# A change to a kernel

A Trainium2 kernel in raw Bass. Each change is traced through the code before it is run; then its result is given, and at the end why.

## The inputs

From the reference program:

~~~python
D_MODEL = 1024
BATCH = 1
SEQ = 1024
DEPTH = 1
ROPE_THETA = 10000.0
EPS = 1e-6
Q_BLOCK = 128
MLA_HEADS = 4
MLA_Q_RANK = 256
MLA_KV_RANK = 256
MLA_NOPE_DIM = 128
MLA_ROPE_DIM = 64
MLA_V_DIM = 128
DIFF_HEADS = 4
DIFF_QK_DIM = 64
DIFF_V_DIM = 2 * DIFF_QK_DIM
MIX_WIDTH = MLA_HEADS * MLA_V_DIM + DIFF_HEADS * DIFF_V_DIM
IN_SPLITS = (MLA_Q_RANK, MLA_KV_RANK, MLA_ROPE_DIM,
             DIFF_HEADS * 2 * DIFF_QK_DIM, DIFF_HEADS * 2 * DIFF_QK_DIM, DIFF_HEADS * DIFF_V_DIM)
IN_COLS = sum(IN_SPLITS)
N_GROUPS = 4
EXPERTS_PER_GROUP = 8
N_EXPERTS = N_GROUPS * EXPERTS_PER_GROUP
TOP_K = 2
D_EXPERT = 512
MOE_BLOCK = 128
CHUNK = 64
N_MIXERS = 2
CONV_WIDTH = 3
N_HEADS = 16
HEAD_DIM = D_MODEL // N_HEADS
LEFT_CHUNKS = 8
BAND = (LEFT_CHUNKS + 1) * CHUNK
MAX_REL_DIST = 256
N_REL = 2 * MAX_REL_DIST + 1
D_FF = (((8 * D_MODEL + 2) // 3 + 255) // 256) * 256
N_CONV_LAYERS = (DEPTH + N_MIXERS - 1) // N_MIXERS
N_ATTN_LAYERS = DEPTH // N_MIXERS
N_ADA = 6
def setup_inputs(seed=0):
    out = dict(first_inputs(seed))
    for name, value in second_inputs(seed + 1).items():
        if name != "x":
            out[name + "_2"] = value
    return out
def setup_inputs(seed=0):
    import zlib
    import numpy as np
    out = dict(_drawn_inputs(seed))
    spreads = {}
    factors = {'norm1_g': 8.0,
     'q_a_norm_g': 8.0,
     'w_q_up': 2.856,
     'kv_a_norm_g': 8.0,
     'lambda_q1': 8.0,
     'lambda_k1': 2.744,
     'lambda_q2': 200.0,
     'lambda_k2': 2.971,
     'subln_g': 8.0,
     'norm2_g': 4.373,
     'b_router_group': 8.0,
     'b_router_expert': 8.0,
     'norm_gains_2': 3.707}
    for name, (base, spread) in spreads.items():
        noise = np.random.default_rng([zlib.crc32(name.encode()), seed]).standard_normal(out[name].shape)
        drawn = base * np.exp(spread * noise) if base else spread * noise
        out[name] = __import__('jax').numpy.asarray(drawn.astype(out[name].dtype))
    for name, factor in factors.items():
        out[name] = (out[name] * factor).astype(out[name].dtype)
    return out
~~~

## The kernel

This version passes the check below. Parts that the changes do not touch are left out, as marked.

~~~python
from contextlib import ExitStack
import numpy as np
import concourse.bass as bass
from concourse import mybir
ALU = mybir.AluOpType
ACT = mybir.ActivationFunctionType
F32 = mybir.dt.float32
F32R = mybir.dt.float32r
U32 = mybir.dt.uint32
AX_X = mybir.AxisListType.X
ds = bass.ds
P = 128
T = 1024
D = 1024
NT = T // P
KD = D // P
HALF = 512
EPS = 1e-6
QR, KVR, NOPE, ROPE, VD = 256, 256, 128, 64, 128
# ... lines 20 to 42 left out
def sems(nc, g, names):
    made = [nc.alloc_semaphore(n) for n in names.split()]
    g.sems += made
    return made
def sum_columns(pe, out, acc, ones):
# ... lines 48 to 50 left out
def sum_rows(pe, out, acc, ones):
# ... lines 52 to 55 left out
def load_piece(eng, job, k, row, done):
    w, b, cond, section, at = job
# ... lines 58 to 62 left out
def add_piece(dve, job, k, row, acc, step):
    cond = job[2]
    if k == 0:
        o = dve.tensor_scalar(acc, row, cond[:, 0:1], None, ALU.mult)
    elif k < KD:
        o = dve.scalar_tensor_tensor(out=acc, in0=row, scalar=cond[:, k:k + 1], in1=acc, op0=ALU.mult, op1=ALU.add)
    else:
        o = dve.tensor_tensor(acc[0:1, :], acc[0:1, :], row[0:1, :], ALU.add)
    o.then_inc(step, 1)
PIECE = KD + 1
# ... lines 73 to 75 left out
def three_passes(pe, out, stat, mov, start, stop):
    for n, (i, j) in enumerate(((0, 0), (1, 0), (0, 1))):
        o = pe.matmul(out, stat[i], mov[j], start=start and n == 0, stop=stop and n == 2)
    return o
# ... lines 80 to 87 left out
def diff_attention(nc, g, a, h_t, h_at):
# ... lines 89 to 94 left out
    with ExitStack() as ctx:
# ... lines 96 to 110 left out
        x_in = (x_in0, x_in1, x_in2, x_in3, x_in4, x_in5, x_in6, x_in7)
        sec_in = (sec_in0, sec_in1, sec_in2, sec_in3, sec_in4, sec_in5, sec_in6, sec_in7)
        def sb(name, shape, dt=F32):
            return ctx.enter_context(nc.sbuf_tensor("ad_" + name, shape, dt))
# ... lines 115 to 118 left out
        raw, rot = [spare[:, j, :] for j in range(3)], spare[:, 3, :]
# ... lines 120 to 123 left out
        qt = [[x[:, j, :] for j in range(2)] for x in (even, odd)]
        kt = [[x[:, 2 + j, :] for j in range(2)] for x in (even, odd)]
# ... lines 126 to 138 left out
        ps = ctx.enter_context(nc.psum_tensor("ad_ps", [P, 2, T], F32))
        ptr = ctx.enter_context(nc.psum_tensor("ad_ptr", [P, NT, P], F32))
        po = ctx.enter_context(nc.psum_tensor("ad_po", [P, HALF], F32))
        pj = ctx.enter_context(nc.psum_tensor("ad_pj", [P, HALF], F32))
# ... lines 143 to 151 left out
        acc = nc.alloc_sbuf_tensor_at("m_acc", [P, 2, D], F32, offset=e0_at)
# ... lines 153 to 168 left out
        for j, group in enumerate(col_rows):
            at = 0
            for name, _, n in group:
                g.col[name] = g.vcol[:, j, at:at + n]
                at += n
# ... lines 174 to 176 left out
        halves = (slice(0, HALF), slice(HALF, T))
        def quad(s):
# ... lines 179 to 184 stand in the diff
            else:
                eng.wait_ge(proj, 2 * (c - LAT) + 2)
        with nc.Block(no_gpsimd_drain=True) as block:
# ... lines 188 to 196 left out
            def _(sp):
                def load(c):
                    if c >= 2:
                        sp.wait_ge(w_low, 2 * (c - 2) + 2)
                    c0 = 4 * P if c < LAT else col0[(c - LAT) % 3] + ((c - LAT) // 3) * P
# ... lines 202 to 221 left out
                for j, group in enumerate(col_rows):
                    at = 0
# ... lines 224 to 259 left out
            def _(pe):
# ... lines 261 to 275 left out
                def section(i):
                    pe.wait_ge(part, KD * (i + 1))
                    sum_columns(pe, pcol[:, i * KD:(i + 1) * KD], acc[:, i, :], g.ones).then_inc(pcol_done, 1)
                def latents():
# ... lines 280 to 282 left out
                    for k in range(KD):
                        pe.wait_ge(lw_low, k + 1)
                        pe.wait_ge(h_low, k + 1)
                        for c in range(4):
                            for hf in range(2):
                                to = (ps[:, c, halves[hf]] if c < 2 else pss[:, halves[hf]] if c == 2 else (pj, po)[hf][:])
# ... lines 289 to 292 left out
                def shared_latent():
                    pe.wait_ge(lat_raw, 1)
                    for hf in range(2):
                        for k in range(KD):
                            if hf == 0 and k % 4 == 0:
                                pe.wait_ge(w_low, k // 4 + 1)
                            o = three_passes(pe, ps[0:ROPE, 0, halves[hf]], [v[:, k, 0:ROPE] for v in w], [v[:, k, halves[hf]] for v in h_t],
# ... lines 300 to 303 left out
                            pe.wait_ge(lat_raw, 3)
                            sum_squares(0)
# ... lines 306 to 317 stand in the diff
                            between()
                    o.then_inc(proj, 1)
# ... lines 320 to 393 left out
            def _(act):
                def w_leading(c, p):
# ... lines 396 to 404 left out
                    part, m = slice(4 * p, 4 * p + 4), width(c)
                    act.activation(w[0][:, part, 0:m], raw_w[:, c % 2, part, 0:m], ACT.Copy).then_inc(w_high, 1)
# ... lines 407 to 413 left out
                def evict(c, hf):
                    n, j = c // 3, c % 3
                    act.wait_ge(proj, 2 * c + hf + 1)
                    if n and j < 2:
# ... lines 418 to 424 stand in the diff
                        act.wait_ge(lat_out, 32)
                    act.activation((qt, kt)[j][n % 2][0], raw[j], ACT.Copy).then_inc(qk_high, 1)
# ... lines 427 to 552 left out
            def _(dve):
# ... lines 554 to 558 left out
                def w_rest_part(c, p):
                    if c >= CHUNKS:
                        return
                    part, m = slice(4 * p, 4 * p + 4), width(c)
# ... lines 563 to 770 left out
def mla_attention(nc, g, a, finished, jobs):
    scale = float(QH) ** -0.5
    STEPS = HEADS * NT
    FIRST = (("pe", 0), ("pe", 1), ("q", 0), ("q", 1), ("v", 0), ("v", 1), ("k", 0), ("k", 1))
# ... lines 775 to 783 left out
    place = {job: n for n, job in enumerate(order)}
    def lows(n):
        return sum(1 for job in order[:n] if job[0] in "qkt")
    with ExitStack() as ctx:
# ... lines 788 to 792 left out
        def sb(name, shape, dt=F32):
            return ctx.enter_context(nc.sbuf_tensor("am_" + name, shape, dt))
# ... lines 795 to 797 left out
        acc = sb("macc", [P, D])
        pieces = PIECE * len(jobs)
        w = [sb(f"w{j}", [P, 2, QH + KVH], F32R) for j in range(2)]
        qraw = sb("qraw", [ROPE, T])
        rot = sb("rot", [ROPE, T])
        vraw = sb("vraw", [P, T])
        shared = nc.alloc_sbuf_tensor_at("am_qk0", [P, 4, T], F32R, offset=g.dmix_at)
        qt = [[shared[:, j, :] for j in range(2)], [sb(f"qt{j}", [P, T], F32R) for j in range(2)]]
        kt = [[shared[:, 2 + j, :] for j in range(2)], [sb(f"kt{j}", [P, T], F32R) for j in range(2)]]
# ... lines 807 to 815 left out
        ps = ctx.enter_context(nc.psum_tensor("am_ps", [P, 2, T], F32))
        ptr = ctx.enter_context(nc.psum_tensor("am_ptr", [P, NT, P], F32))
        po = ctx.enter_context(nc.psum_tensor("am_po", [P, HALF], F32))
        pj = ctx.enter_context(nc.psum_tensor("am_pj", [P, HALF], F32))
# ... lines 820 to 825 stand in the diff
            @block.gpsimd
            def _(pool):
                nc.clear_and_free_semaphores(finished)
                for t in range(2):
                    load_piece(pool, jobs[0], t, rows[t], part_in[t])
                for t in range(pieces):
                    i, k = t // PIECE, t % PIECE
                    cond, row = jobs[i][2], rows[t % 2]
                    pool.wait_ge(part_in[t % 2], 16 * (t // 2 + 1))
                    if t:
                        pool.wait_ge(step, t)
# ... lines 837 to 855 left out
            def _(sp):
# ... lines 857 to 877 left out
                for h in range(HEADS):
                    sp.dma_start(g.dmix[:, h, :], g.o_dram[h]).then_inc(g.o_in[h], 16)
# ... lines 880 to 895 stand in the diff
                    pj_free(place["t", h, hf])
                    pe.wait_ge(pj_out, place["v", h, 1] + 1)
                    for n in range(4):
                        o = pe.transpose(pj[:, n * P:(n + 1) * P], vraw[:, hf * HALF + n * P:hf * HALF + (n + 1) * P], g.ident[:])
                    o.then_inc(proj, 1)
                def ahead(job, h):
                    if job is None:
                        return
                    kind, hf = job
                    if kind == "t":
# ... lines 906 to 963 left out
            def _(act):
                def w_leading(n):
                    if n == 0:
                        act.wait_ge(g.mla_in, 32)
                    else:
                        act.wait_ge(w_in, 32 * n)
                        act.wait_ge(proj, place["k", n - 1, 1] + 1)
                    act.activation(w[0][:], raw_w[:], ACT.Copy).then_inc(w_high, 1)
                def evict(kind, n, hf):
                    at = place[kind, n, hf]
                    act.wait_ge(proj, at + 1)
# ... lines 975 to 991 stand in the diff
                        return
                    kind, hf = job
                    n = h if kind == "t" else h + 1
                    if n < HEADS:
                        evict(kind, n, hf)
                def pe_leading(n):
                    act.wait_ge(roped, n + 1)
                    act.activation(qpe[n % 2][0:ROPE, :], qraw[:], ACT.Copy).then_inc(pe_high, 1)
# ... lines 1000 to 1044 left out
            def _(dve):
                def w_rest(n):
                    dve.wait_ge(w_high, n + 1)
                    dve.tensor_tensor(w[1][:], raw_w[:], w[0][:].bitcast(F32), ALU.subtract).then_inc(w_low, 1)
                def rest(kind, n, hf):
                    dve.wait_ge(pj_out, place[kind, n, hf] + 1)
                    if kind == "t":
# ... lines 1052 to 1058 stand in the diff
                    kind, hf = job
                    n = h if kind == "t" else h + 1
                    if n < HEADS:
                        rest(kind, n, hf)
                def by_angles(n):
                    dve.wait_ge(swapped, 32 * (n + 1))
                    dve.tensor_tensor(qraw[:], qraw[:], g.cs[0:ROPE, 0, :], ALU.mult).then_inc(cos_done, 1)
                    dve.tensor_tensor(rot[:], rot[:], g.cs[0:ROPE, 1, :], ALU.mult).then_inc(sin_done, 1)
                def rope_sum(n):
                    dve.wait_ge(cos_done, n + 1)
                    dve.wait_ge(sin_done, n + 1)
                    dve.tensor_tensor(qraw[:], qraw[:], rot[:], ALU.add).then_inc(roped, 1)
# ... lines 1071 to 1125 left out
def attention_out(nc, g, a, mix_b, consts, load_router, w_in, b_in, jobs):
    with ExitStack() as ctx:
# ... lines 1128 to 1133 left out
        row_in, x_in, x_out = (row_in0, row_in1, row_in2), (x_in0, x_in1, x_in2), (x_out0, x_out1, x_out2)
        h_out, part_in, raw_in = (h_out0, h_out1), (part_in0, part_in1), (raw_in0, raw_in1)
        def sb(name, shape, dt=F32):
            return ctx.enter_context(nc.sbuf_tensor("po_" + name, shape, dt))
        wr, br = consts[0:2]
        raw, dmix = g.raw, g.dmix
# ... lines 1140 to 1149 left out
        acc = sb("macc", [P, 2, D])
# ... lines 1151 to 1157 left out
        halves = (slice(0, HALF), slice(HALF, D))
        def bank(n):
            return n if n < 4 else n % 2
# ... lines 1161 to 1476 left out
    def sb(name, shape):
        return where.enter_context(nc.sbuf_tensor("r_" + name, shape, F32, side="right"))
# ... lines 1479 to 1491 left out
        step, ex, prefix, done, gated, spread, table, known, listed, owners, owned = sems(nc, g, "r_step r_ex r_prefix r_done r_gated r_spread r_table r_known r_listed "
                                                                                             "r_owners r_owned")
        def sb(name, shape, dt=F32):
            return ctx.enter_context(nc.sbuf_tensor("r_" + name, shape, dt))
# ... lines 1496 to 1668 left out
def experts(nc, g, a, finished, ahead):
    PIECES, RAW, CUT = 12, E_RAW, 6
    with ExitStack() as ctx:
# ... lines 1672 to 1675 left out
        y_out, got, raw_in, idx_ready = (y_out0, y_out1), g.e_got, g.e_raw_in, g.e_idx_ready
        def sb(name, shape, dt=F32):
            return ctx.enter_context(nc.sbuf_tensor("e_" + name, shape, dt))
        raw, idx, xg = g.e_raw, g.e_idx, g.e_xg
# ... lines 1680 to 1682 left out
        at = sb("at", [P, FE])
# ... lines 1684 to 1688 left out
        py = ctx.enter_context(nc.psum_tensor("e_py", [P, D], F32))
# ... lines 1690 to 1692 left out
        y_rows = g.y_dram.rearrange("(n p) d -> n p d", p=P)
# ... lines 1694 to 1701 left out
        with nc.Block(no_gpsimd_drain=True) as block:
# ... lines 1703 to 1802 left out
            def _(dve):
# ... lines 1804 to 1823 left out
                def step(j, b, r):
# ... lines 1825 to 1856 left out
            def _(act):
# ... lines 1858 to 1877 left out
                def step(j, b):
# ... lines 1879 to 1913 left out
                store_y(2 * m, 0)
                store_y(2 * m + 1, 1)
# ... lines 1916 to 1922 stand in the diff
                 "asked raw_in0 raw_in1 raw_in2 high low used c_out u_done t1 t2 t3 freed y_high y_low halo "
                 "part_in0 part_in1 step sec_ps sec_out")
        (sums, col_out, ab, x_out, rows_in0, rows_in1, rows_in2, rows_in3, first, added, x_sq, x_root, x_inv, normed, n_sq,
         n_root, n_inv, unit_done, turned, full_done, h_high, h_low,
         asked, raw_in0, raw_in1, raw_in2, high, low, used, c_out, u_done, t1, t2, t3, freed, y_high, y_low, halo,
         part_in0, part_in1, step, sec_ps, sec_out) = sems(nc, g, " ".join("s_" + s for s in names.split()))
        raw_in, part_in = (raw_in0, raw_in1, raw_in2), (part_in0, part_in1)
# ... lines 1930 to 1935 stand in the diff
        cc = sb("cc", [P, T])
        full = nc.alloc_sbuf_tensor_at("s_full", [P, 2, HALF], F32, offset=full_at)
        u = sb("u", [P, T + 2])
        t = nc.alloc_sbuf_tensor_at("s_t", [P, 2, T], F32, offset=g.gate_at)
        ss = sb("ss", [P, 6, NT])
        ps = [ctx.enter_context(nc.psum_tensor(f"s_ps{i}", [P, 1, T], F32)) for i in range(3)]
        pm = ctx.enter_context(nc.psum_tensor("s_pm", [P, D], F32))
        pieces = PIECE * len(jobs)
        to = [(g.gate2[:, 0, :], True), (g.mod2[:, 1, 0:KD], False), (g.mod2[:, 1, KD:], False), (g.gate2[:, 1, :], True)]
# ... lines 1945 to 1947 left out
        halves = (slice(0, HALF), slice(HALF, T))
        def unit(n):
# ... lines 1950 to 1955 left out
        with nc.Block(no_gpsimd_drain=True) as block:
            @block.sync
            def _(sp):
                sp.wait_ge(rows_in[0], 32)
                for j, s in enumerate(order):
                    sp.dma_start(raw[:, j], w_v[:, :, s, 0:P]).then_inc(raw_in[j], 16)
# ... lines 1962 to 1964 left out
                with sp.Fori(1, KD) as f:
                    for j, s in enumerate(order):
# ... lines 1967 to 1972 stand in the diff
                for n in range(NT):
                    if n >= 4:
# ... lines 1975 to 1980 left out
                for t in range(2):
                    load_piece(pool, jobs[0], t, parts[:, t, :], part_in[t])
                for t in range(2, pieces):
                    pool.wait_ge(step, t - 1)
                    load_piece(pool, jobs[t // PIECE], t % PIECE, parts[:, t % 2, :], part_in[t % 2])
            @block.tensor
            def _(pe):
# ... lines 1988 to 2006 left out
                def product(f, j, h):
                    pe.wait_ge(low, 3 * f + j + 4)
                    if j == 0:
                        pe.wait_ge(c_out, f + 1)
                    elif j == 1:
# ... lines 2012 to 2014 left out
                    for k in range(KD):
                        o = three_passes(pe, ps[j][:, 0, halves[h]], [x[:, j, k, :] for x in w], [x[:, k, halves[h]] for x in h_t],
                                         k == 0, k == KD - 1)
                    if h == 1:
                        o.then_inc(used, 1)
                def section(i):
                    pe.wait_ge(step, PIECE * (i + 1))
                    if i:
                        pe.wait_ge(sec_out, i)
                    (sum_rows if to[i][1] else sum_columns)(pe, pm, acc, g.ones).then_inc(sec_ps, 1)
                pe.sem_inc(used, 3)
                pe.wait_ge(acc_in, 48)
                for i in range(2):
                    sum_columns(pe, ps[2][:, 0, i * KD:(i + 1) * KD], parts[:, i, :], g.ones).then_inc(sums, 1)
# ... lines 2029 to 2031 left out
                pe.wait_ge(low, 6)
# ... lines 2033 to 2043 left out
                for j in range(3):
                    for k in range(4, KD):
# ... lines 2046 to 2056 stand in the diff
                def leading(f, j):
                    act.wait_ge(raw_in[j], 16 * f + 16)
                    act.wait_ge(used, 3 * f + j + 1)
                    act.activation(w[0][:, j], raw[:, j], ACT.Copy).then_inc(high, 1)
# ... lines 2061 to 2096 left out
                def section(i):
                    act.wait_ge(sec_ps, i + 1)
                    act.activation(to[i][0], pm[:, 0:(D if to[i][1] else KD)], ACT.Copy).then_inc(sec_out, 1)
# ... lines 2100 to 2130 left out
                scaled(7)
                for c in range(KD, 2 * KD):
# ... lines 2133 to 2139 stand in the diff
            def _(dve):
                dve.sem_inc(low, 3)
# ... lines 2142 to 2145 left out
                def rest(f, j):
                    dve.wait_ge(high, 3 * f + j + 1)
                    dve.tensor_tensor(w[1][:, j], raw[:, j], w[0][:, j].bitcast(F32), ALU.subtract).then_inc(low, 1)
                def add(n):
                    dve.wait_ge(rows_in[n % 4], 32 * (n // 4 + 1))
                    if n == 0:
                        dve.wait_ge(x_in, 16)
# ... lines 2153 to 2166 left out
                def split(c):
                    half, k = c // KD, c % KD
                    dve.wait_ge(full_done, c + 1)
                    dve.tensor_copy(h_t[0][:, k, halves[half]], full[:, c % 2, :]).then_inc(h_high, 1)
                    dve.wait_ge(h_high, c + 1)
                    dve.tensor_tensor(h_t[1][:, k, halves[half]], full[:, c % 2, :], h_t[0][:, k, halves[half]].bitcast(F32),
                                      ALU.subtract).then_inc(h_low, 1)
                def add_part(t):
                    i, k = t // PIECE, t % PIECE
                    dve.wait_ge(part_in[t % 2], 16 * (t // 2 + 1))
                    if t:
                        dve.wait_ge(step, t)
                    if k == 0 and i:
# ... lines 2180 to 2192 stand in the diff
                    dve.scalar_tensor_tensor(out=t[:, 1, :], in0=u[:, 1:T + 1], scalar=cw[:, ds(KD + f, 1)],
                                             in1=t[:, 0, :], op0=ALU.mult, op1=ALU.add).then_inc(t2, 1)
# ... lines 2195 to 2218 stand in the diff
                dve.tensor_copy(g.b_col[:], g.mod2[:, 0, 0:8]).then_inc(ab, 1)
                add(0)
# ... lines 2221 to 2249 left out
                inverse(7)
                for c in range(KD, 2 * KD):
# ... lines 2252 to 2258 stand in the diff
    N1 = N0 + 7 * NS
    NH = NT // 2
    KH = KD // 2
    with ExitStack() as ctx:
        names = ("raw_in0 raw_in1 raw_in2 raw_in3 gain_in gg o_high o_low xr_in0 xr_in1 xr_in2 xr_in3 xs_out0 xs_out1 xs_out2 xs_out3 "
                 "done squared rooted inv scaled added xsq xroot xinv unit_done turned h_done ab "
                 "w_in0 w_in1 high low used b_high b_low t_made silu p1_out u2_done c11_done x_done u3_done c22_done c12_done c21_done "
                 "s_made s11 s12 acted")
        (raw_in0, raw_in1, raw_in2, raw_in3, gain_in, gg, o_high, o_low, xr_in0, xr_in1, xr_in2, xr_in3, xs_out0, xs_out1, xs_out2, xs_out3,
         done, squared, rooted, inv, scaled, added, xsq, xroot, xinv, unit_done, turned, h_done, ab,
         w_in0, w_in1, high, low, used, b_high, b_low, t_made, silu, p1_out, u2_done, c11_done, x_done, u3_done, c22_done, c12_done, c21_done,
         s_made, s11, s12, acted) = sems(nc, g, " ".join("w_" + s for s in names.split()))
# ... lines 2271 to 2273 left out
        raw_in, xr_in, xs_out = (raw_in0, raw_in1, raw_in2, raw_in3), (xr_in0, xr_in1, xr_in2, xr_in3), (xs_out0, xs_out1, xs_out2, xs_out3)
        w_in, a_out, d_in, a_in = (w_in0, w_in1), (a_out0, a_out1), (d_in0, d_in1), (a_in0, a_in1, a_in2, a_in3)
        def at(name, shape, offset, dt=F32):
            return nc.alloc_sbuf_tensor_at("w_" + name, shape, dt, offset=offset)
        o_at = []
        wo = []
        for j in range(2):
            o_at.append(nc.sbuf_base)
            wo.append(ctx.enter_context(nc.sbuf_tensor(f"w_out{j}", [P, KD, D], F32R)))
        e_at = nc.sbuf_base
        term = ctx.enter_context(nc.sbuf_tensor("w_term", [P, D], F32))
        xr01 = ctx.enter_context(nc.sbuf_tensor("w_xr", [P, 2, D], F32))
        unit = ctx.enter_context(nc.sbuf_tensor("w_unit", [P, D], F32))
        ring = [ctx.enter_context(nc.sbuf_tensor(f"w_ring{j}", [P, 7, KH, P], F32R)) for j in range(2)]
# ... lines 2288 to 2293 stand in the diff
        gr = g.gate2[:, 0, :]
        h = at("h", [P, KD, T], y_at[0])
        of = [at(f"o_full{j}", [P, KD, D], o_at[j]) for j in range(2)]
# ... lines 2297 to 2302 left out
        B11, B21 = pair_of(y_t[1], lo_half), pair_of(y_t[1], hi_half)
# ... lines 2304 to 2312 left out
        a_t = [[y_t[1][:, 4 + c, lo_half] for c in range(4)], [y_t[1][:, 4 + c, hi_half] for c in range(4)]]
# ... lines 2314 to 2317 left out
        rows = at("rows", [P, NT, D], y_at[0])
        ps = ctx.enter_context(nc.psum_tensor("w_ps", [P, 8, HALF], F32))
        w_up = a["ffn_w_gate_up_2"][0].rearrange("(k p) (s n) -> p s k n", p=P, s=2)
        w_down = a["ffn_w_down_2"][0].rearrange("(f p) n -> f p n", p=P)
# ... lines 2322 to 2327 stand in the diff
            return (7 * b + q) % 8
        def slot(n):
            return (n + 6) % 7
        def operand(n):
            if n < N0 or n >= N1:
                m = n if n < N0 else n - N1
                return raw[:, (m // 4) % 2, m % 2, back if m % 4 >= 2 else front, :]
            i, q = (n - N0) // 7, (n - N0) % 7
            return strassen_operand(i % 2, q)
        def strassen_operand(b, q):
            if q in (0, 1, 6):
                return raw[:, b, q // 6, front if q == 0 else back, :]
            return s_tmp[{3: 0, 2: 1, 4: 2, 5: 3}[q]]
        d_banks = ((2, 4), (4, 6), (6, 8), (0, 2))
# ... lines 2342 to 2352 stand in the diff
                    for u in range(2):
                        sp.dma_start(raw[:, b, u], w_up[:, u, :, ds(f * P, P)]).then_inc(w_in[b], 16)
                sp.wait_ge(o_low, KD)
# ... lines 2356 to 2364 left out
                for s in range(2, 4):
                    sp.wait_ge(low, 4 * (s - 1))
# ... lines 2367 to 2439 left out
            def _(pe):
# ... lines 2441 to 2510 left out
                for hh in range(2):
                    for f in range(KF):
# ... lines 2513 to 2515 left out
                        for m in range(NH):
                            if f == 0:
# ... lines 2518 to 2521 left out
                                elif m >= 2:
                                    pe.wait_ge(acted, KF + m - 1)
                            for c in range(2):
                                o = three_passes(pe, ps[:, d_banks[m][0] + c, :], [v[t % 4][:, m * P:(m + 1) * P] for v in a_t],
                                                 [v[t % 2][:, c * HALF:(c + 1) * HALF] for v in d_w], f == 0, f == KF - 1)
                            if f == KF - 1 and m < NH - 1:
                                o.then_inc(down, 1)
                        o.then_inc(d_used, 1)
# ... lines 2530 to 2537 stand in the diff
                        act.wait_ge(gg, 1)
# ... lines 2539 to 2542 left out
                    act.activation(unit[:].rearrange("p (c n) -> p c n", c=2), tile_ps(n), ACT.Square, accum_out=ss[:, 0, n:n + 1]).then_inc(squared, 1)
                    act.wait_ge(squared, n + 1)
                    act.activation(ss[:, 1, n:n + 1], ss[:, 0, n:n + 1], ACT.Sqrt, bias=g.eps[:], scale=1.0 / D).then_inc(rooted, 1)
                def x_square(n):
# ... lines 2547 to 2549 left out
                    to = tile_ps(n) if n else unit[:].rearrange("p (c n) -> p c n", c=2)
                    act.activation(to, xr[n % 4].rearrange("p (c n) -> p c n", c=2), ACT.Square, accum_out=ss[:, 3, n:n + 1]).then_inc(xsq, 1)
# ... lines 2552 to 2590 left out
                def pair(i, b, r):
# ... lines 2592 to 2597 left out
                    for q in range(2, 6):
                        next_leading(i + 1, 1 - b, q)
# ... lines 2600 to 2605 stand in the diff
                act.wait_ge(w_in[1], 32)
                for n in range(4, 7):
# ... lines 2608 to 2729 left out
                    out_square(1, m)
            @block.vector
# ... lines 2732 to 2738 stand in the diff
                    dve.wait_ge(inv, n + 1)
                    dve.scalar_tensor_tensor(out=term[:].rearrange("p (c n) -> p c n", c=2), in0=tile_ps(n), scalar=ss[:, 2, n:n + 1],
                                             in1=gr.rearrange("p (c n) -> p c n", c=2), op0=ALU.mult, op1=ALU.mult).then_inc(scaled, 1)
                    dve.wait_ge(scaled, n + 1)
                    dve.wait_ge(xr_in[n % 4], 16 * (n // 4 + 1))
                    dve.tensor_tensor(xr[n % 4], xr[n % 4], term[:], ALU.add).then_inc(added, 1)
# ... lines 2745 to 2747 left out
                def rest(n, to, src):
                    dve.wait_ge(high, n + 1)
                    dve.tensor_tensor(ring[1][:, to], src, ring[0][:, to].bitcast(F32), ALU.subtract).then_inc(low, 1)
# ... lines 2751 to 2806 left out
                dve.scalar_tensor_tensor(out=g.a_col[:], in0=g.mod2[:, 1, 8:16], scalar=1.0, in1=g.col["g2"], op0=ALU.add, op1=ALU.mult)
                dve.tensor_copy(g.b_col[:], g.mod2[:, 1, 0:8]).then_inc(ab, 1)
# ... lines 2809 to 2815 stand in the diff
                evict(0)
                evict(1)
# ... lines 2818 to 2935 left out
def build(nc, a, out, stop=None):
    g = Program()
    with ExitStack() as ctx:
        g.sems = []
        def sb(name, shape, dt=F32):
            return ctx.enter_context(nc.sbuf_tensor(name, shape, dt))
        g.ident = sb("ident", [P, P])
        g.ones = sb("ones", [P, P])
# ... lines 2944 to 2962 left out
        g.y_dram = nc.dram_tensor("y_rows", [Y_BLOCKS * P, D], F32, kind="Internal").ap()
        def pair(where, name, chunks):
            return [where.enter_context(nc.sbuf_tensor(f"{name}{j}", [P, chunks, T], F32R)) for j in range(2)]
        first_sections = [(a["w_ada"], a["b_ada"], g.cond[:, 0, :], 2 + n, n) for n in range(4)]
        second_sections = [(a["ada_w_2"], a["ada_b_2"], g.cond[:, 1, :], n, 4 + n) for n in range(6)]
        mixed = ExitStack()
        with ExitStack() as early:
            g.cs = early.enter_context(nc.sbuf_tensor("cos_sin", [P, 2, T], F32, side="right"))
            g.lat, g.lat_at = [], []
            for j in range(2):
                g.lat.append(early.enter_context(nc.sbuf_tensor(f"lat{j}", [P, 4, T], F32R, side="right")))
# ... lines 2974 to 2977 left out
            with ExitStack() as hidden:
                h_t, h_at = [], []
                for j in range(2):
                    h_t.append(hidden.enter_context(nc.sbuf_tensor(f"h1_{j}", [P, KD, T], F32R, side="right")))
                    h_at.append(nc.sbuf_top)
                diff_attention(nc, g, a, h_t, h_at)
            g.mix_a = [mixed.enter_context(nc.sbuf_tensor(f"mix_a{j}", [P, HEADS, T], F32R)) for j in range(2)]
            g.raw = mixed.enter_context(nc.sbuf_tensor("raw_rows", [P, 2, D], F32))
            g.dmix_at = nc.sbuf_base
            g.dmix = mixed.enter_context(nc.sbuf_tensor("dmix", [P, HEADS, T], F32))
            g.raw_in = [nc.alloc_semaphore(f"raw_in{k}") for k in range(2)]
            g.o_in = [nc.alloc_semaphore(f"o_in{h}") for h in range(HEADS)]
# ... lines 2990 to 2993 left out
        with ExitStack() as first:
            g.gate = first.enter_context(nc.sbuf_tensor("gate", [P, 2, D], F32, side="right"))
            g.gate_at = nc.sbuf_top
            mix_b = [mixed.enter_context(nc.sbuf_tensor(f"mix_b{j}", [P, HEADS, T], F32R)) for j in range(2)]
# ... lines 2998 to 3005 left out
            g.gate2 = ctx.enter_context(nc.sbuf_tensor("gate2", [P, 2, D], F32))
            held = ExitStack()
            parts = held.enter_context(nc.sbuf_tensor("section_rows", [P, 2, D], F32))
            fg_at = nc.sbuf_base
            acc = held.enter_context(nc.sbuf_tensor("section_sum", [P, D], F32))
            fg = nc.alloc_sbuf_tensor_at("final_gain", [P, D], F32, offset=fg_at)
            expert_in = ExitStack()
            g.e_raw = expert_in.enter_context(nc.sbuf_tensor("e_raw", [P, E_RAW, 2, FE], F32))
            g.e_idx = [expert_in.enter_context(nc.sbuf_tensor(f"e_idx{b}", [P, 1], U32)) for b in range(2)]
            g.e_xg = [expert_in.enter_context(nc.sbuf_tensor(f"e_xg{b}", [P, D], F32)) for b in range(2)]
            g.e_raw_in = [nc.alloc_semaphore(f"e_raw_in{r}") for r in range(E_RAW)]
            g.e_got = [nc.alloc_semaphore(f"e_got{b}") for b in range(2)]
            g.e_idx_ready = nc.alloc_semaphore("e_idx_ready")
# ... lines 3019 to 3024 left out
            x2_in, acc_in = sems(nc, g, "x2_in column_parts_in")
            def ahead(sp):
                sp.dma_start(g.x[:], g.x_dram.rearrange("(n p) d -> p n d", p=P)).then_inc(x2_in, 16)
                for i in range(2):
                    sp.dma_start(parts[:, i, :], g.acc_dram[4 + i]).then_inc(acc_in, 16)
                sp.dma_start(fg[:], a["final_norm_g"].partition_broadcast(P)).then_inc(acc_in, 16)
            with expert_in:
                experts(nc, g, a, finished, ahead)
            h_t, h_at = [], []
            for j in range(2):
                h_at.append(nc.sbuf_base)
                h_t.append(hidden.enter_context(nc.sbuf_tensor(f"h2_{j}", [P, KD, T], F32R)))
            room = nc.alloc_sbuf_tensor_at("h2_room", [P, KD, T], F32, offset=h_at[1])
            with x2:
                x_at = nc.sbuf_top
                y_rows = x2.enter_context(nc.sbuf_tensor("y_pairs", [P, 4, 2, D], F32, side="right"))
# ... lines 3041 to 3049 stand in the diff
    ang = inv.astype(np.float32)[:, None] * np.arange(T, dtype=np.float32)[None, :]
# ... lines 3051 to 3084 left out
~~~

## The check

Each version is built for the chip and then run in the instruction-level simulator with its race detector on. The run must end, and the outputs must be finite and agree with the reference within bounds. A version can fail by a data race, a semaphore race, a deadlock, NaN or inf, wrong values, a read of memory that it has not written, or a refusal by the build. The simulator fills memory that was never written with NaN and refuses most reads of bytes that still belong to an earlier tile.

## Change 1, to the kernel above

~~~diff
--- before.py
+++ after.py
@@ -179,6 +179,8 @@
             return slice((s % 4) * P, (s % 4 + 1) * P)
         def width(c):
             return ROPE if c == LAT - 1 else P
+        def projected(c, hf):
+            return (po if c < 3 and hf else pj)[:]
         def chunk_done(eng, c):
             if c < LAT:
                 eng.wait_ge(kproj, 1)
@@ -306,12 +308,14 @@
                     o.then_inc(kproj, 1)
                     sum_squares(1)
                 def project(c, hf, between=None):
-                    if 2 * c + hf:
+                    if c >= 3:
                         pe.wait_ge(pj_out, 2 * c + hf)
+                    elif c:
+                        pe.wait_ge(pj_out, 2 * c + hf - 1)
                     for k in range(KD):
                         if hf == 0 and k % 4 == 0:
                             pe.wait_ge(w_low, 2 * (LAT + c) + k // 4 + 1)
-                        o = three_passes(pe, pj[:], [x[:, k, :] for x in w], [x[:, k, halves[hf]] for x in h_t], k == 0, k == KD - 1)
+                        o = three_passes(pe, projected(c, hf), [x[:, k, :] for x in w], [x[:, k, halves[hf]] for x in h_t], k == 0, k == KD - 1)
                         if hf == 1 and k == 3:
                             o.then_inc(w_used, 1)
                         if k == 3 and between is not None:
@@ -418,7 +422,7 @@
                         act.wait_ge(qk_ready, 2 * (n - 1) + j + 1)
                     if n and j == 2:
                         act.wait_ge(vturned, n)
-                    act.activation(raw[j][:, halves[hf]], pj[:], ACT.Copy).then_inc(pj_out, 1)
+                    act.activation(raw[j][:, halves[hf]], projected(c, hf), ACT.Copy).then_inc(pj_out, 1)
                 def qk_leading(n, j):
                     act.wait_ge(roped, 2 * n + j + 1)
                     if n == 1:
@@ -820,6 +824,8 @@
         halves = (slice(0, HALF), slice(HALF, T))
         first_col = {"pe": NOPE, "q": 0, "k": QH, "v": QH + NOPE}
         latent = {"pe": 0, "q": 0, "k": 2, "v": 2}
+        def bank(n):
+            return (po if n < len(FIRST) and n % 2 else pj)[:]
         def quad(s):
             return slice((s % 4) * P, (s % 4 + 1) * P)
         with nc.Block(no_gpsimd_drain=True) as block:
@@ -880,16 +886,17 @@
             @block.tensor
             def _(pe):
                 def pj_free(n):
-                    if n:
-                        pe.wait_ge(pj_out, n)
-                        if lows(n):
-                            pe.wait_ge(pj_low, lows(n))
+                    before = n - 1 if n < len(FIRST) else n
+                    if before > 0:
+                        pe.wait_ge(pj_out, before)
+                        if lows(before):
+                            pe.wait_ge(pj_low, lows(before))
                 def project(kind, n, hf):
                     pj_free(place[kind, n, hf])
                     pe.wait_ge(w_low, n + 1)
                     m, c0 = (ROPE if kind == "pe" else P), first_col[kind]
                     for k in range(2):
-                        o = three_passes(pe, pj[0:m, :], [x[:, k, c0:c0 + m] for x in w],
+                        o = three_passes(pe, bank(place[kind, n, hf])[0:m, :], [x[:, k, c0:c0 + m] for x in w],
                                          [x[:, latent[kind] + k, halves[hf]] for x in g.lat], k == 0, k == 1)
                     o.then_inc(proj, 1)
                 def turn_v(h, hf):
@@ -975,17 +982,17 @@
                     if kind == "pe":
                         if n:
                             act.wait_ge(pe_low, n)
-                        to, src = qraw[:, halves[hf]], pj[0:ROPE, :]
+                        to, src = qraw[:, halves[hf]], bank(at)[0:ROPE, :]
                     elif kind == "v":
                         if n:
                             act.wait_ge(proj, place["t", n - 1, 1] + 1)
-                        to, src = vraw[:, halves[hf]], pj[:]
+                        to, src = vraw[:, halves[hf]], bank(at)
                     elif kind == "t":
                         if n:
                             act.wait_ge(pv_low, 2 * n)
                         to, src = v[0][:, 4 * hf:4 * hf + 4, :].rearrange("p n d -> p (n d)"), pj[:]
                     else:
-                        to, src = (qt if kind == "q" else kt)[n % 2][0][:, halves[hf]], pj[:]
+                        to, src = (qt if kind == "q" else kt)[n % 2][0][:, halves[hf]], bank(at)
                     act.activation(to, src, ACT.Copy).then_inc(pj_out, 1)
                 def ahead(job, h):
                     if job is None:
@@ -1052,7 +1059,7 @@
                         to = [x[:, 4 * hf:4 * hf + 4, :].rearrange("p n d -> p (n d)") for x in v]
                     else:
                         to = [x[:, halves[hf]] for x in (qt if kind == "q" else kt)[n % 2]]
-                    dve.tensor_tensor(to[1], pj[:], to[0].bitcast(F32), ALU.subtract).then_inc(pj_low, 1)
+                    dve.tensor_tensor(to[1], bank(place[kind, n, hf]), to[0].bitcast(F32), ALU.subtract).then_inc(pj_low, 1)
                 def ahead(job, h):
                     if job is None or job[0] not in "qkt":
                         return
@@ -1916,7 +1923,7 @@
                 for b in range(2):
                     act.wait_ge(y_out[b], 16 * m + 32)
                     act.sem_inc(all_done, 1)
-def combine_conv(nc, g, a, x_in, acc_in, parts, acc, fg, h_t, room, y_t, y, jobs):
+def combine_conv(nc, g, a, x_in, acc_in, parts, acc, fg, h_t, room, y_t, y, o_in, jobs):
     with ExitStack() as ctx:
         names = ("sums col_out ab x_out rows_in0 rows_in1 rows_in2 rows_in3 first added x_sq x_root x_inv normed n_sq n_root n_inv "
                  "unit_done turned full_done h_high h_low "
@@ -1930,6 +1937,7 @@
         rows_in = (rows_in0, rows_in1, rows_in2, rows_in3)
         def sb(name, shape, dt=F32):
             return ctx.enter_context(nc.sbuf_tensor("s_" + name, shape, dt))
+        o_early_at = nc.sbuf_base
         raw = sb("raw", [P, 3, KD, P])
         w = [sb(f"w{j}", [P, 3, KD, P], F32R) for j in range(2)]
         full_at = nc.sbuf_base
@@ -1967,6 +1975,9 @@
                         sp.wait_ge(low, 3 * f + j + 1)
                         sp.sem_inc(asked, 1)
                         sp.dma_start(raw[:, j], w_v[:, :, s, ds(f * P, P)]).then_inc(raw_in[j], 16)
+                for k in range(3):
+                    sp.wait_ge(low, 3 * KD + k + 1)
+                    sp.dma_start(raw[:, k].rearrange("p k q -> p (k q)"), a["conv_w_out_2"][0][k * P:(k + 1) * P, :]).then_inc(o_in[k], 16)
                 sp.wait_ge(x_out, 16 * NT)
             @block.gpsimd
             def _(pool):
@@ -2046,11 +2057,12 @@
                         first_product(1, j, k)
                 for f in range(1, KD):
                     for j in range(3):
-                        if j == 1 and f % 2 == 0:
+                        if (f, j) in ((3, 1), (5, 1), (7, 1)):
                             section(f // 2 - 1)
+                        if (f, j) == (7, 2):
+                            section(3)
                         product(f, j, 0)
                         product(f, j, 1)
-                section(3)
             @block.scalar
             def _(act):
                 act.sem_inc(c_out, 1)
@@ -2133,7 +2145,7 @@
                     affine(c)
                 for f in range(KD):
                     chunk(f, f == KD - 1)
-                    if f and f % 2 == 0:
+                    if f in (3, 5, 7):
                         section(f // 2 - 1)
                 section(3)
             @block.vector
@@ -2180,13 +2192,15 @@
                         dve.wait_ge(sec_ps, i)
                     add_piece(dve, jobs[i], k, parts[:, t % 2, :], acc[:], step)
                 def chunk(f, last):
-                    part = PIECE * (f // 2) + 4 * (f % 2)
+                    def part(t):
+                        if not last:
+                            add_part(5 * f + t)
                     dve.wait_ge(c_out, f + 2)
                     if not last:
                         rest(f + 1, 0)
                     dve.wait_ge(used, 3 * f + 5)
                     dve.tensor_tensor(u[:, 2:], cc[:], ps[1][:, 0, :], ALU.mult).then_inc(u_done, 1)
-                    add_part(part)
+                    part(0)
                     dve.wait_ge(u_done, f + 2)
                     dve.tensor_scalar(t[:, 0, :], u[:, 0:T], cw[:, ds(f, 1)], None, ALU.mult).then_inc(t1, 1)
                     dve.wait_ge(t1, f + 1)
@@ -2195,24 +2209,25 @@
                     dve.wait_ge(t2, f + 1)
                     dve.scalar_tensor_tensor(out=t[:, 0, :], in0=u[:, 2:T + 2], scalar=cw[:, ds(2 * KD + f, 1)],
                                              in1=t[:, 1, :], op0=ALU.mult, op1=ALU.add).then_inc(t3, 1)
-                    add_part(part + 1)
+                    part(1)
                     dve.wait_ge(t3, f + 1)
                     if not last:
                         rest(f + 1, 1)
                     dve.wait_ge(used, 3 * f + 6)
                     dve.tensor_tensor(t[:, 1, :], t[:, 0, :], ps[2][:, 0, :], ALU.mult).then_inc(freed, 1)
-                    if f % 2:
-                        add_part(part + 2)
+                    part(2)
                     dve.wait_ge(freed, f + 2)
                     if not last:
                         rest(f + 1, 2)
                     if f == 0:
                         dve.wait_ge(x_out, 16 * NT)
                     dve.tensor_copy(y_t[0][:, ds(f, 1), :], t[:, 1:2, :]).then_inc(y_high, 1)
-                    add_part(part + 2 + f % 2)
+                    part(3)
                     dve.wait_ge(y_high, f + 1)
                     dve.tensor_tensor(y_t[1][:, ds(f, 1), :], t[:, 1:2, :], y_t[0][:, ds(f, 1), :].bitcast(F32), ALU.subtract).then_inc(y_low, 1)
-                    add_part(part + 3 + f % 2)
+                    part(4)
+                    if f == KD - 2:
+                        part(5)
                     dve.wait_ge(y_low, f + 1)
                 dve.wait_ge(col_out, 1)
                 dve.scalar_tensor_tensor(out=g.a_col[:], in0=g.mod2[:, 0, 8:16], scalar=1.0, in1=g.col["g0"], op0=ALU.add, op1=ALU.mult)
@@ -2252,7 +2267,8 @@
                     split(c)
                 for f in range(KD):
                     chunk(f, f == KD - 1)
-def conv_out_ffn(nc, g, a, y_t, y_at, out):
+    return o_early_at
+def conv_out_ffn(nc, g, a, y_t, y_at, o_in, o_early_at, out):
     NC = 2
     NS = KF - NC
     N0 = 4 * NC
@@ -2288,6 +2304,7 @@
         raw_at = nc.sbuf_base
         raw = ctx.enter_context(nc.sbuf_tensor("w_raw", [P, 2, 2, KD, P], F32))
         o_raw = at("o_raw", [P, 4, D], raw_at)
+        o_early = at("o_early", [P, 3, D], o_early_at)
         ss = ctx.enter_context(nc.sbuf_tensor("w_ss", [P, 12, NT], F32))
         act_rows = at("act", [P, 2, T], g.gate_at)
         xr = [xr01[:, 0, :], xr01[:, 1, :], act_rows[:, 0, :], act_rows[:, 1, :]]
@@ -2322,6 +2339,8 @@
         w_out = a["conv_w_out_2"][0]
         out_rows = out[0].rearrange("(n p) d -> p n d", p=P)
         x_v = g.x_dram.rearrange("(n p) d -> n p d", p=P)
+        def out_raw(k):
+            return o_early[:, k, :] if k < 3 else o_raw[:, (k - 3) % 4, :]
         def tile_ps(n):
             return ps[:, 2 * (n % 3):2 * (n % 3) + 2, :]
         def bank(b, q):
@@ -2342,11 +2361,11 @@
         with nc.Block(no_gpsimd_drain=True) as block:
             @block.sync
             def _(sp):
-                sp.dma_start(unit[:], a["norm_gains_2"][0, 1].partition_broadcast(P)).then_inc(gain_in, 16)
-                for k in range(KD):
-                    if k >= 4:
+                for k in range(3, KD):
+                    if k >= 7:
                         sp.wait_ge(o_low, k - 3)
-                    sp.dma_start(o_raw[:, k % 4, :], w_out[k * P:(k + 1) * P, :]).then_inc(raw_in[k % 4], 16)
+                    sp.dma_start(o_raw[:, (k - 3) % 4, :], w_out[k * P:(k + 1) * P, :]).then_inc(raw_in[(k - 3) % 4], 16)
+                sp.dma_start(term[:], a["norm_gains_2"][0, 1].partition_broadcast(P)).then_inc(gain_in, 16)
                 for n in range(4):
                     sp.dma_start(xr[n], x_v[n]).then_inc(xr_in[n], 16)
                 def load_pair(s, f, b):
@@ -2530,8 +2549,11 @@
             @block.scalar
             def _(act):
                 def out_high(k):
-                    act.wait_ge(raw_in[k % 4], 16 * (k // 4 + 1))
-                    act.activation(wo[0][:, k, :], o_raw[:, k % 4, :], ACT.Copy).then_inc(o_high, 1)
+                    if k < 3:
+                        act.wait_ge(o_in[k], 16)
+                    else:
+                        act.wait_ge(raw_in[(k - 3) % 4], 16 * ((k - 3) // 4 + 1))
+                    act.activation(wo[0][:, k, :], out_raw(k), ACT.Copy).then_inc(o_high, 1)
                 def square(n):
                     act.wait_ge(done, n + 1)
                     if n == 0:
@@ -2600,6 +2622,7 @@
                     silu_second(i)
                 for k in range(KD):
                     out_high(k)
+                act.wait_ge(o_low, 3)
                 act.wait_ge(w_in[0], 32)
                 for n in range(4):
                     leading(n, slot(n), operand(n))
@@ -2732,7 +2755,7 @@
             def _(dve):
                 def out_low(k):
                     dve.wait_ge(o_high, k + 1)
-                    dve.tensor_tensor(wo[1][:, k, :], o_raw[:, k % 4, :], wo[0][:, k, :].bitcast(F32), ALU.subtract).then_inc(o_low, 1)
+                    dve.tensor_tensor(wo[1][:, k, :], out_raw(k), wo[0][:, k, :].bitcast(F32), ALU.subtract).then_inc(o_low, 1)
                 def evict(n):
                     dve.wait_ge(rooted, n + 1)
                     dve.reciprocal(ss[:, 2, n:n + 1], ss[:, 1, n:n + 1]).then_inc(inv, 1)
@@ -2809,7 +2832,7 @@
                 for k in range(KD):
                     out_low(k)
                 dve.wait_ge(gain_in, 16)
-                dve.tensor_tensor(gr, gr, unit[:], ALU.mult).then_inc(gg, 1)
+                dve.tensor_tensor(gr, gr, term[:], ALU.mult).then_inc(gg, 1)
                 dve.wait_ge(gg, 1)
                 for n in range(7):
                     rest(n, slot(n), operand(n))
@@ -3041,9 +3064,10 @@
                 y_at = (x_at, nc.sbuf_top)
                 y_t = [nc.alloc_sbuf_tensor_at(f"y2_{j}", [P, KD, T], F32R, offset=y_at[j]) for j in range(2)]
                 with hidden:
-                    combine_conv(nc, g, a, x2_in, acc_in, parts, acc, fg, h_t, room, y_t, y_rows, second_sections[2:6])
+                    o_in = sems(nc, g, "out_w_in0 out_w_in1 out_w_in2")
+                    o_early_at = combine_conv(nc, g, a, x2_in, acc_in, parts, acc, fg, h_t, room, y_t, y_rows, o_in, second_sections[2:6])
                 held.close()
-                conv_out_ffn(nc, g, a, y_t, y_at, out)
+                conv_out_ffn(nc, g, a, y_t, y_at, o_in, o_early_at, out)
 def constants():
     half = ROPE // 2
     inv = np.float32(10000.0) ** (-np.arange(0, ROPE, 2, dtype=np.float32) / np.float32(ROPE))
~~~

### Trace

1. Hunks in order.
- `projected(c, hf)`: bank `po` for c<3, hf=1, otherwise `pj`.
- Diff `project`: waits on `pj_out` relaxed by one for c=1,2 and dropped for c=0. `evict` reads the same bank.
- MLA: `bank(n)` puts odd n<8 in `po`. `pj_free`, `evict` and `rest` follow.
- `combine_conv`: takes `o_in`, records `o_early_at` at `raw`, and sp loads three rows into `raw`.
- PE sections move to (3,1), (5,1), (7,1), (7,2). ACT sections move to f=3, 5, 7 and the end.
- DVE `chunk`: pieces become 5f+t for f<7, plus a sixth at f=6.
- `conv_out_ffn`: `o_early`, the `out_raw` split, the gain moved from `unit` to `term`, and ACT `wait_ge(o_low, 3)`.
- `build` allocates `o_in` and passes the offset on.

2. Diff projection banks. (1,0) writes `pj` after `pj_out` 1, so (0,0) is evicted. (1,1) writes `po` after 2, so (0,1) is evicted. (2,0) waits 3 and (2,1) waits 4. (3,0) waits 6, which covers everything. Each reuse is closed by `pe.wait_ge(pj_out, 2 * c + hf - 1)` or the c>=3 form. For (0,1) no `pj_out` wait remains, and `po` was last written in `latents` for c=3, hf=1. Its eviction and the `lat_raw` count that covers it lie in left-out lines, so this stays open, weakly.

3. MLA banks. n=1 has before=0 and writes `po` fresh. n=2 waits `pj_out` 1. n=4 reuses q0's `pj`: before=3, so `pj_out` 3 and `lows(3)`=1, which covers q0's DVE reader. n=5 reuses q1's `po`: before=4, lows 2. n=7 reuses v1's `po`: before=6, so `pj_out` 6. With FIRST taken as leading `order` (its construction is left out), n=8 waits for 8 evictions and all four lows, so a later PV matmul into `po` after the v transposes finds k1 read. ACT and DVE reads of one bank are ordered by `dve.wait_ge(pj_out, place[kind, n, hf] + 1)`.

4. `o_early` placement. `combine_conv` starts above parts (8 KiB), acc (4 KiB) and h2 (64 KiB). `conv_out_ffn` starts after those are freed: wo 64 KiB, term 4, xr 8, which is 76 KiB again. So `o_early` (12 KiB) covers `unit` (4 KiB) and the first 8 KiB of `ring[0]`. Does anything write there before the rows are consumed? The gain now goes to `term`. ACT's `leading` into the ring comes after `act.wait_ge(o_low, 3)`. Squares into `unit` come after the DVE's `gg`, which follows every `out_low`. No overwrite is seen.

5. The early load itself. sp waits `low` 25+k. DVE's `rest(7, k)` raises `low` to 3+21+k+1 = 25+k, and that instruction is the last reader of `raw[:, k]`; its wait on `high` covers ACT. The load reuses dead bytes. The row loop in the next phase is consistent: k=3..6 use slots 0..3, k=7 waits `o_low` 4, and slot 0's earlier row 3 has been split by then. ACT waits 16*((k-3)//4+1), which gives 32 for k=7.

6. Piece coverage. `pieces` = 9*4 = 36. Chunks f=0..6 give 5 each, 0..34, and f=6 adds 5*6+5 = 35. The calls run in increasing order, so the `step` waits are met in order.

7. Do the moved sections agree with the moved pieces? Piece 9 is the first of section 1. It falls at 5*1+4, so it is `part(4)` of DVE chunk 1. There i=1 and k=0, so `if k == 0 and i: dve.wait_ge(sec_ps, i)` demands `sec_ps` >= 1. The only printed producer is PE `section(0)`, through `.then_inc(sec_ps, 1)`, and it is now issued at (f,j) = (3,1).

8. What must PE pass before (3,1)?
- `product(2, j)`: needs `low` 3*2+j+4 = 10, 11, 12. DVE starts `low` at 3, rest(0,*) gives 6, rest(1,*) in chunk 0 gives 9, and rest(2,*) in chunk 1 gives 12. rest(2,2) precedes `part(3)`, so PE passes f=2.
- `product(3, 0, 0)`: needs `low` 3*3+0+4 = 13. That comes from `rest(3, 0)`, which is `rest(f + 1, 0)` in DVE chunk 2.

DVE is one in-order queue, standing in chunk 1 at the wait for `sec_ps` 1. It cannot reach chunk 2. PE stands at `low` 13 and cannot reach `section(0)`. The cycle closes: DVE `sec_ps`>=1 → PE section 0 → PE product(3,0) → `low`>=13 → DVE chunk 2.

9. Is the semaphore base misread? SP's reload waits `low` 3f+j+1, which is 4 for f=1, j=0, i.e. rest(0,0) done. DVE chunk 1 waits `used` 8, which is 3 initial plus products (0,*) and (1,0), (1,1). Both agree with the base of 3. Could ACT break the loop? ACT raises neither `sec_ps` nor `low`.

10. The old placing as a check on the reading. Chunk 0 did pieces 0..3 and chunk 1 did 4..8. Piece 9 came in chunk 2 after rest(3,0), while PE's section 0 stood at (2,1), which needed only `low` 10 before it. That order had no cycle. The new schedule pulls piece 9 into chunk 1 and pushes section 0 to (3,1), moving both ends against each other.

11. Later sections, briefly. Piece 18 is 5*3+3, in chunk 3, and needs section 1 at (5,1), behind product(5,0) with `low` 19 from chunk 4. The same cycle would recur. Piece 27 is 5*5+2, in chunk 5; it needs section 2 at (7,1) behind product(7,0), `low` 25 from chunk 6. It fails as well.

12. Weighing. The bank changes hold on the printed lines, with one left-out `lat_raw` count. The section schedule in `combine_conv` blocks on every timing, because both waits rest on in-order queues. The forecast is a hang, with DVE in chunk 1 waiting on `sec_ps` and PE at product(3,0) waiting on `low`.

Verdict before the run: it deadlocks (chance of passing: 3 in 100).

### Result

The version deadlocked.

~~~text
DeadlockException: Deadlock detected!
simulate(): machine quiescent with 6 timeline(s) still parked — deadlock:
  Core 0: DVE waits for PE, PE waits for DVE.
  The program has branches, so an instruction said to be still to come may never run.
  Core 0: DVE is stuck at I-10987 (TensorScalarPtr, kernel.py:66): s_sec_ps (Sem114) is 0 and must be >= 1. PE I-9748 (Matmult, kernel.py:54) would add 1, but comes 51 instructions after I-9695, where PE is stuck; 3 more instructions would add to it.
  Core 0: PE is stuck at I-9695 (EventSemaphore, just before kernel.py:78): s_low (Sem100) is 12 and must be >= 13. DVE I-10991 (TensorTensor, kernel.py:2160) would add 1, but comes 2 instructions after I-10987, where DVE is stuck; 14 more instructions would add to it.
  Core 0: SP is stuck at I-8963 (EventSemaphore, just before kernel.py:1977): s_low (Sem100) is 12 and must be >= 13. DVE I-10991 (TensorTensor, kernel.py:2160) would add 1, but comes 2 instructions after I-10987, where DVE is stuck; 14 more instructions would add to it.
  Core 0: ACT is stuck at I-10693 (EventSemaphore, just before kernel.py:2105): s_used (Sem101) is 12 and must be >= 13. PE I-9745 (Matmult, kernel.py:78) would add 1, but comes 49 instructions after I-9695, where PE is stuck; 14 more instructions would add to it.
  Core 0: PL is stuck at I-9073 (DMACopy, kernel.py:60): s_step (Sem113) is 9 and must be >= 10. DVE I-10987 (TensorScalarPtr, kernel.py:66) would add 1, but DVE is stuck at it; 26 more instructions would add to it.
~~~

## Why change 1 failed

Another version passed the same check. Against the failing version (the hunks that bear on the fault; 4 others are left out):

~~~diff
--- before.py
+++ after.py
@@ -1937,8 +1937,10 @@
         rows_in = (rows_in0, rows_in1, rows_in2, rows_in3)
         def sb(name, shape, dt=F32):
             return ctx.enter_context(nc.sbuf_tensor("s_" + name, shape, dt))
+        accs = (acc, sb("macc", [P, D]))
         o_early_at = nc.sbuf_base
         raw = sb("raw", [P, 3, KD, P])
+        o_early = nc.alloc_sbuf_tensor_at("out_w_early", [P, 3, D], F32, offset=o_early_at)
         w = [sb(f"w{j}", [P, 3, KD, P], F32R) for j in range(2)]
         full_at = nc.sbuf_base
         cc = sb("cc", [P, T])
@@ -2032,7 +2034,7 @@
                     pe.wait_ge(step, PIECE * (i + 1))
                     if i:
                         pe.wait_ge(sec_out, i)
-                    (sum_rows if to[i][1] else sum_columns)(pe, pm, acc, g.ones).then_inc(sec_ps, 1)
+                    (sum_rows if to[i][1] else sum_columns)(pe, pm, accs[i % 2], g.ones).then_inc(sec_ps, 1)
                 pe.sem_inc(used, 3)
                 pe.wait_ge(acc_in, 48)
                 for i in range(2):
@@ -2188,9 +2190,9 @@
                     dve.wait_ge(part_in[t % 2], 16 * (t // 2 + 1))
                     if t:
                         dve.wait_ge(step, t)
-                    if k == 0 and i:
-                        dve.wait_ge(sec_ps, i)
-                    add_piece(dve, jobs[i], k, parts[:, t % 2, :], acc[:], step)
+                    if k == 0 and i >= 2:
+                        dve.wait_ge(sec_ps, i - 1)
+                    add_piece(dve, jobs[i], k, parts[:, t % 2, :], accs[i % 2][:], step)
                 def chunk(f, last):
                     def part(t):
                         if not last:
~~~

`chunk` now calls `part(t)` as `add_part(5 * f + t)`, so piece 9 (section 1, k = 0) runs as `part(4)` of chunk 1. There `if k == 0 and i: dve.wait_ge(sec_ps, i)` asks for 1. The increment comes from PE's `section(0)`, moved to (3,1), behind `product(3, 0, 0)`, which waits for `low` 3*3+0+4 = 13. After `rest(2, 2)`, `low` is 3+9 = 12; 13 comes from `rest(3, 0)` in chunk 2, behind the blocked piece on the in-order DVE queue. The message shows both halves: `s_sec_ps` 0 against 1, `s_low` 12 against 13. SP, ACT and PL are parked behind them.

In the passing kernel piece 9 came in chunk 2 after `rest(3, 0)`, and section 0 stood at (2,1), behind `low` 10 only.

The repair alternates `accs[i % 2]` in the PE and DVE code and waits `sec_ps` for i - 1 only from i = 2. Piece 18 in chunk 3 then needs section 0, reachable through `low` 13 of chunk 2. Piece 27 in chunk 5 needs section 1, behind `low` 19 of chunk 4. That cures the cycle.

The deciding rule is the code's own waits plus in-order issue. A chip would hang too: the skill's hang page lists an unsatisfiable set of semaphore waits as a cause (not run).

The trace in hindsight. Steps 7 and 8 decided it, naming the DVE and PE waits that the message prints, with `low` at 12 against 13. Step 10 rightly found why the old placing had no cycle.

Step 11's later cycles at pieces 18 and 27 recount correctly for the failing version but were not reached (not run). The passing version does not have them, because its wait is one section looser.

Step 2 left the first `po` write open on unprinted `lat_raw` lines, and step 3 assumed that FIRST leads `order`. No printed hunk of the passing version touches the bank changes, but four hunks are left out, so this does not settle them. The printed hunks do change the early load: `macc` moves `o_early_at` up by 4 KiB, and `combine_conv` gets a tensor `out_w_early` at that offset. The run that passed therefore does not vouch for the early load as steps 4 and 5 judged it.

To carry over. When accumulation pieces move earlier and the matmul section that frees their accumulator moves later, recompute for each section's first piece which chunk waits on the section, and which chunk feeds the products queued ahead of that section.
